# A change to a kernel

A Trainium2 kernel in raw Bass. Each change is traced through the code before it is run; then its result is given, and at the end why.

## The inputs

From the reference program:

~~~python
D_MODEL = 1024
BATCH = 1
SEQ = 256
DEPTH = 2
GRID_W = 64
CTX_LEN = 256
N_MIXERS = 3
CHUNK = 64
EPS = 1e-6
ALPHA = (2 * DEPTH) ** 0.25
BETA = (8 * DEPTH) ** -0.25
M_INNER = 2 * D_MODEL
M_HEADS = 4
M_DV = M_INNER // M_HEADS
M_DQK = M_DV // 2
M_CONV = 3
A_HEADS = 8
A_QLORA = 384
A_KVLORA = 256
A_DNOPE = 128
A_DROPE = 64
A_DV = 128
ROPE_BASE = 10000.0
Q_BLOCK = 128
G_HEADS = 4
G_DK = D_MODEL // (2 * G_HEADS)
G_DV = D_MODEL // G_HEADS
G_RANK = 16
G_TAU = 16.0
FFN_DIM = 2816
FFN_CONV = 3
D_MIX = D_MODEL
N_MIXERS_2 = 4
GROUP_W = D_MIX // N_MIXERS_2
N_PARTS = 10
D_IN = N_PARTS * GROUP_W
CONV_A_K = 31
DIFF_HEADS = 4
DIFF_DQK = GROUP_W // (2 * DIFF_HEADS)
DIFF_DV = 2 * DIFF_DQK
ROPE_HALF = DIFF_DQK // 2
CHUNK_2 = 128
SG_GROUPS = 4
SG_DIM = GROUP_W // SG_GROUPS
CONV_D_K = 3
D_FF = 4 * D_MODEL
_drawn_inputs = setup_inputs
def setup_inputs(seed=0):
    out = dict(first_inputs(seed))
    for name, value in second_inputs(seed + 1).items():
        if name != "x":
            out[name + "_2"] = value
    return out
def setup_inputs(seed=0):
    import zlib
    import numpy as np
    out = dict(_drawn_inputs(seed))
    spreads = {}
    factors = {'ada_b': 3.916,
     'ffn_conv_b': 8.0,
     'm_conv_b': 6.625,
     'm_norm_g': 8.0,
     'a_w_dq': 8.0,
     'a_q_norm': 8.0,
     'a_w_uq': 8.0,
     'a_w_dkv': 4.399,
     'a_kv_norm': 8.0,
     'a_w_ukv': 3.143,
     'a_w_out': 4.073,
     'conv_a_b_2': 8.0,
     'ln_a_g_2': 7.239,
     'ln_a_b_2': 64.0,
     'lam_q1_2': 3.938,
     'lam_k1_2': 5.672,
     'lam_q2_2': 8.0,
     'lam_k2_2': 8.0,
     'subln_g_2': 7.194,
     'sg_ln_g_2': 7.737,
     'sg_ln_b_2': 64.0,
     'sg_b_2': 7.562,
     'norm2_g_2': 3.477}
    for name, (base, spread) in spreads.items():
        noise = np.random.default_rng([zlib.crc32(name.encode()), seed]).standard_normal(out[name].shape)
        drawn = base * np.exp(spread * noise) if base else spread * noise
        out[name] = jnp.asarray(drawn.astype(out[name].dtype))
    for name, factor in factors.items():
        out[name] = (out[name] * factor).astype(out[name].dtype)
    return out
~~~

## The kernel

This version passes the check below. Parts that the changes do not touch are left out, as marked.

~~~python
import math
from contextlib import ExitStack
import numpy as np
import concourse.bass as bass
from concourse import mybir
F32 = mybir.dt.float32
F32R = mybir.dt.float32r
ALU = mybir.AluOpType
ACT = mybir.ActivationFunctionType
AX_X = mybir.AxisListType.X
P = 128
D = 1024
DT = D // P
CTX = 256
T = 512
LAT = slice(CTX, T)
# ... lines 17 to 19 left out
FFN_T = 22
MLA_H = 8
RING = 4
BANKS = 4
UNIT = 1024
LINE = 512
OFF_LINE = 16
LEAD = 2
CONV_TAPS = 11
ADA_LAYER = 6 * D // P
ADA0 = 2 * D // P
ADA_RING = 2
MLA_SCALE = 192 ** -0.5
DIFF_SCALE = 32 ** -0.5
# ... lines 34 to 40 stand in the diff
def rng(full):
    return slice(0, T) if full else LAT
def span(*starts, width=P):
    return np.concatenate([np.arange(s, s + width) for s in starts])
class Linear:
    def __init__(self, name, source, k_tiles, groups, full=True, token_major=False, freed_by="act", row0=0,
                 kc=None, order=None):
# ... lines 48 to 50 left out
        self.kc = kc or UNIT // self.width
# ... lines 52 to 72 left out
    both = [(k, j) for i in range(19) for k, j in ((i, 1), (12 + i, 0))]
# ... lines 74 to 83 left out
        for half in range(2):
# ... lines 85 to 111 left out
        for half in range(2):
# ... lines 113 to 141 left out
LIN, PHASES, UNITS, TILES, ADA_MACS = plan()
hid0 = {"f0": 0, "f1": 22, "g0": 44, "g1": 76}
def ada_conds(f):
    layer, m = divmod(f, ADA_LAYER)
# ... lines 146 to 176 left out
def two_stacks(nc, A):
    with ExitStack() as ctx:
        def sb(name, shape, dt=F32, stack=ctx, line=32):
            return stack.enter_context(nc.sbuf_tensor(name, shape, dt, align_bytes=line))
        sems = {}
        def sem(name):
            if name not in sems:
                sems[name] = ctx.enter_context(nc.semaphore(name))
            return sems[name]
        mod_dot = sb("mod_dot", [P, 2, 48, 2])
        ones = sb("ones", [P, P])
        ident = sb("ident", [P, P])
        vec1 = sb("vec1", [P, NV1])
        cond = sb("cond", [P, 2, 8, 2])
        mod = sb("mod", [P, 2, 48, 2])
        small = sb("small", [P, 64])
        eps = sb("eps", [P, 1])
        raw = sb("raw", [P, RING, UNIT], line=LINE)
        w_hi = sb("w_hi", [P, RING, UNIT], F32R)
        w_lo = sb("w_lo", [P, RING, UNIT], F32R)
        ada_ring = sb("ada_ring", [P, ADA_RING, D])
        ada_junk = sb("ada_junk", [P, D])
        crow = sb("crow", [P, 2, D])
# ... lines 200 to 202 left out
        xv = sb("xv", [P, 16 * T])
        X = xv[:, 0:8 * T].rearrange("p (t n) -> p t n", n=T)
        TMP = xv[:, 8 * T:16 * T].rearrange("p (t n) -> p t n", n=T)
        V = xv[:, :].rearrange("p (s e) -> p s e", e=4 * T)
        MEAN, RSTD = TMP[:, 6], TMP[:, 7]
        with ExitStack() as st:
            m_hi = sb("m_hi", [P, 16, T], F32R, st, LINE)
            with ExitStack() as inner:
                qk = sb("qk", [P, 16, T], F32, inner)
            hs = sb("hs", [P, 16, T], F32R, st)
            wgt = sb("wgt", [P, 8 * T], F32, st)
            rows = sb("rows", [P, T], F32, st)
            with ExitStack() as inner:
# ... lines 216 to 222 stand in the diff
        mneg = wgt[:, 3840:3872].rearrange("p (d b h) -> p d b h", d=2, b=4)
        floor = wgt[:, 3872:3904].rearrange("p (d b h) -> p d b h", d=2, b=4)
        den = wgt[:, 3904:3912].rearrange("p (d b) -> p d b", d=2)
        inv = wgt[:, 3912:3920].rearrange("p (d b) -> p d b", d=2)
        hsq = wgt[:, 3920:3924]
        hrs = wgt[:, 3924:3928]
        def hs_hi(i):
            return hs[:, hs_tile(i), :]
        def gated(h, b):
            if h % 2 == 0:
                return og[:, 12 + b, :]
# ... lines 234 to 245 left out
        with ExitStack() as st:
            vec2 = sb("vec2", [P, NV2], F32, st)
            h_hi = sb("h_hi", [P, 8, T], F32R, st, LINE)
            h_lo = sb("h_lo", [P, 8, T], F32R, st)
# ... lines 250 to 252 left out
            with ExitStack() as inner:
# ... lines 254 to 263 left out
                vm = sb("vm", [P, 4, D], F32, inner)
# ... lines 265 to 278 left out
        PS = ctx.enter_context(nc.psum_tensor("PS", [P, 8, T], F32))
# ... lines 280 to 285 left out
        def columns_at(tensor, i, full, cols=slice(0, T)):
            return tensor[:, i, cols] if full else packed(tensor, i)
        def SQ(n):
            return TMP[:, 4 + n % 2]
        def out_bank(h):
            return 7 if h == MLA_H - 1 else 2 + h % 2
        def turned_probs(h):
# ... lines 293 to 305 stand in the diff
                    sp.wait_ge(sem("w_split"), u - RING + 1)
                n = A["units_width"][u]
                sp.dma_start(raw[:, w_slot(u), 0:n], A["weights"][u, :, 0:n]).then_inc(sem(f"raw_in{w_slot(u)}"), 16)
                if u == 0:
                    for i in range(2):
                        sp.dma_start(MT[:, 4 * i:4 * i + 4, :], A["x0"][:, 4 * i:4 * i + 4, :]).then_inc(sem(f"x0_in{i}"), 16)
                while ada_out < len(ADA_MACS) and (ada_out < ADA_RING or ADA_MACS[ada_out - ADA_RING][0] + RING - 1 <= u):
                    if ada_out >= ADA_RING:
                        sp.wait_ge(sem("ada_mac"), ada_steps(ada_out - ADA_RING + 1))
                    slot = ada_out % ADA_RING
                    sp.dma_start(ada_ring[:, slot, :], A["ada"][ada_out]).then_inc(sem(f"ada_in{slot}"), 16)
                    ada_out += 1
            sp.wait_ge(sem("out_done"), 16)
        @block.gpsimd
        def _(pool):
            pool.wait_ge(sem("h_lo"), 8)
            for i, half in enumerate((h0_hi, h0_lo)):
                pool.dma_start(A["h0_spill"][:, 8 * i:8 * i + 8, :], half[:]).then_inc(sem("h0_out"), 16)
            pool.wait_ge(sem("up_c"), 16)
            pool.dma_start(gate_w[:], A["gate_w"]).then_inc(sem("gate_w_in"), 16)
            pool.wait_ge(sem("h0_out"), 32)
            last = LIN["qk"].u0 + 28
            for c in range(4):
                _, _, _, what, value = UNITS[last + c]
                pool.wait_ge(sem(what), value)
                pool.dma_start(m_hi[:, 4 * c:4 * c + 4, :], A["h0_spill"][:, 4 * c:4 * c + 4, :]).then_inc(sem(f"h0_in{c}"), 16)
            for h in range(NH):
                for i in range(8):
                    d, b = divmod(i, 4)
                    pool.wait_ge(sem("expw"), 8 * h + i + 1)
                    lo, hi = w_span(b)
                    if (d, b) == (1, 1):
                        ap, at = WD[:, d, lo + P:hi], 0
                    else:
                        ap, at = WD[:, d, hi - CTX:hi], (b % 2) * P
# ... lines 341 to 345 left out
            pool.dma_start(X[:, :, :], A["x0"]).then_inc(sem("x_in"), 16)
            pool.wait_ge(sem("ada_mac"), ada_steps(BLOCK_MACS))
            pool.dma_start(crow[:].rearrange("p v k -> p (v k)"), A["crow"][1:2, :].broadcast_to([P, 2 * D])).then_inc(sem("crow_in1"), 16)
            pool.wait_ge(sem("tile_done"), LIN["dkv"].t0)
            pool.dma_start(vec2[:], A["vec2"]).then_inc(sem("vec2_in"), 16)
            pool.dma_start(arope[:], A["arope"]).then_inc(sem("arope_in"), 16)
            pool.dma_start(arot[:], A["arot"]).then_inc(sem("arope_in"), 16)
            pool.wait_ge(sem("h_lo"), 8 * 3)
            pool.dma_start(X[:, :, 0:CTX], A["ctx2"]).then_inc(sem("ctx2_in"), 16)
            for l in range(2):
                pool.wait_ge(sem("tile_done"), LIN["zg1" if l else "kv0"].t0)
                for name, dst, src in (("drope", drope, A["drope"]), ("drot", drot, A["drot"]), ("sgw", sgw, A["sgw"][l])):
                    pool.dma_start(dst[:], src).then_inc(sem("mix_in"), 16)
                for g in range(4):
                    pool.dma_start(sgb[64 * (g % 2):64 * (g % 2) + 64, g // 2, :],
                                   A["sgb"][l, g:g + 1, :].broadcast_to([64, P])).then_inc(sem("mix_in"), 16)
            pool.wait_ge(sem("final"), 8)
            pool.dma_start(A["out"], X[:, :, LAT]).then_inc(sem("out_done"), 16)
        @block.tensor
# ... lines 365 to 385 stand in the diff
                    pe.wait_ge(sem(what), value)
                r = rng(ph.full)
                for g in range(FRONT.get(name, 0), len(ph.groups)):
                    for c, ks in enumerate(ph.chunks):
                        u = ph.u0 + g * ph.nch + c
                        s = w_slot(u)
                        pe.wait_ge(sem("w_split"), u + 1)
                        for m in range(ph.tpg):
                            t = ph.t0 + g * ph.tpg + m
                            if c == 0 and t >= BANKS:
                                freed, n = TILES[t - BANKS]
                                pe.wait_ge(sem(f"free_{freed}"), n)
                            for kk, k in enumerate(ks):
                                if each and g == 0 and m == 0:
                                    pe.wait_ge(sem(each[0]), each[1] + k + 1)
                                if ph.token_major:
                                    at = slice(kk * ph.width, (kk + 1) * ph.width)
                                    pairs = [(hi(k)[:, m * P:(m + 1) * P], w_hi[:, s, at]),
                                             (hi(k)[:, m * P:(m + 1) * P], w_lo[:, s, at]),
                                             (lo(k)[:, m * P:(m + 1) * P], w_hi[:, s, at])]
                                    out = PS[:, t % BANKS, 0:ph.width]
                                else:
                                    at = slice(kk * ph.width + m * P, kk * ph.width + (m + 1) * P)
                                    pairs = [(w_hi[:, s, at], hi(k)), (w_hi[:, s, at], lo(k)), (w_lo[:, s, at], hi(k))]
                                    out = PS[:, t % BANKS, r]
                                for i, (a, b) in enumerate(pairs):
                                    mm = pe.matmul(out, a, b, start=(k == 0 and i == 0),
                                                   stop=(k == ph.k_tiles - 1 and i == 2))
                            if c == ph.nch - 1:
                                mm.then_inc(sem("tile_done"), 1)
                            elif m == ph.tpg - 1:
                                mm.then_inc(sem("unit_used"), 1)
                        if between:
                            between(g, c)
                    if behind:
                        behind(g)
            def front(names, hi, lo, each):
                r = rng(LIN[names[0]].full)
                parts = [(LIN[name], g, m) for name in names for g in range(FRONT[name]) for m in range(LIN[name].tpg)]
                def products(ph, g, m, k):
                    t, c = ph.t0 + g * ph.tpg + m, k // ph.kc
                    u = ph.u0 + g * ph.nch + c
                    if m == 0 and k % ph.kc == 0:
                        pe.wait_ge(sem("w_split"), u + 1)
                    if k == 0 and t >= BANKS:
                        freed, n = TILES[t - BANKS]
                        pe.wait_ge(sem(f"free_{freed}"), n)
                    at = k % ph.kc * ph.width + m * P
                    w = (w_hi[:, w_slot(u), at:at + P], w_lo[:, w_slot(u), at:at + P])
                    for i, (a, b) in enumerate(((w[0], hi(k)), (w[0], lo(k)), (w[1], hi(k)))):
                        mm = pe.matmul(PS[:, t % BANKS, r], a, b, start=(k == 0 and i == 0), stop=(k == 7 and i == 2))
                    if k == 7:
                        mm.then_inc(sem("tile_done"), 1)
                    elif m == ph.tpg - 1 and k % ph.kc == ph.kc - 1:
                        mm.then_inc(sem("unit_used"), 1)
                for k in range(OUTER):
                    pe.wait_ge(sem(each[0]), each[1] + k + 1)
                    for ph, g, m in parts:
                        products(ph, g, m, k)
                for ph, g, m in parts:
                    for k in range(OUTER, 8):
                        if (ph, g, m) == parts[0]:
                            pe.wait_ge(sem(each[0]), each[1] + k + 1)
                        products(ph, g, m, k)
# ... lines 450 to 459 left out
            def keep_busy(n, bank=7):
                for _ in range(n):
                    pe.matmul(PS[:, bank, LAT][:, 0:P], ones[:], ones[:], start=True, stop=True)
            def residual_product(name, hi, lo, full, mean, **more):
                r = rng(full)
                if mean:
                    n, width = nln[0], T if full else CTX
                    def first_sum(g):
                        if g == 1:
                            pe.wait_ge(sem("tiles_added"), nacc[0] + 1)
                            pe.matmul(PS[:, 4, r], ones[:], MEAN[:, r], start=True, stop=True).then_inc(sem("shift_sum"), 1)
                    linear(name, hi, lo, behind=first_sum, **more)
# ... lines 472 to 475 left out
                    pe.matmul(PS[:, 4, r], ones[:], MEAN[:, r], start=True, stop=False)
# ... lines 477 to 479 left out
                    pe.matmul(PS[:, 5, r], ones[:], RSTD[:, r], start=True, stop=False)
                    pe.wait_ge(sem("free_dve"), LIN[name].free0 + 8)
                    pe.matmul(PS[:, 4, r], ones[:], X[:, 7, r], start=False, stop=True).then_inc(sem("xsum"), 1)
                    pe.wait_ge(sem("sq_made"), nsq[0])
                    pe.matmul(PS[:, 5, r], ones[:], SQ(nsq[0] - 1)[:, 0:width], start=False, stop=True).then_inc(sem("sq_used"), 1)
                else:
                    linear(name, hi, lo, **more)
# ... lines 487 to 490 left out
                    pe.matmul(PS[:, 5, r], ones[:], RSTD[:, r], start=True, stop=True).then_inc(sem("xsum"), 1)
                if name != "g1out1":
                    keep_busy(({True: 14, False: 8} if mean else {True: 14, False: 7})[full])
            pe.wait_ge(sem("cond"), 1)
            first_modulation()
            h0 = (lambda k: h0_hi[:, k, :], lambda k: h0_lo[:, k, :])
            mx = (lambda k: m_hi[:, k, :], lambda k: m_lo[:, k, :])
            heads = (hs_hi, lambda k: m_lo[:, k, :])
# ... lines 499 to 505 stand in the diff
                for k in range(16):
                    w = slice(k * 16, (k + 1) * 16)
                    for i, (a, b) in enumerate(((gate_hi, m_hi), (gate_hi, m_lo), (gate_lo, m_hi))):
                        mm = pe.matmul(PS[0:16, 4, :], a[:, w], b[:, k, :], start=(k == 0 and i == 0), stop=(k == 15 and i == 2))
                mm.then_inc(sem("gate_mm"), 1)
            def gate_rows():
                pe.wait_ge(sem("gate_all"), 1)
                for q in range(4):
                    at = 8 * (q % 2) + 4 * (q // 2)
                    pe.matmul(PS[0:4, 4 + q, :], ident[0:16, at:at + 4], gate_all[:], start=True, stop=True)\
                        .then_inc(sem("gate_rows"), 1)
            def gate_columns():
                pe.wait_ge(sem("gate_m"), 1)
                pe.wait_ge(sem("gate_pre"), 4)
                for i in range(4):
                    for b in range(4):
                        at = 16 * i + 4 * b
                        mm = pe.transpose(PS[:, 4, at:at + 4], gates[:, 2 + i, b * P:(b + 1) * P], ident[0:4, 0:4])
# ... lines 524 to 531 left out
            keep_busy(18)
            linear("qk", *mx, each=("xc_lo", 0), behind=behind_qk)
            def gate_tile(h, b):
                ph, n = LIN["og"], 4 * h + b
# ... lines 536 to 564 left out
            def turn_weights(h):
                for b in range(4):
# ... lines 567 to 570 left out
                    lo, _ = w_span(b)
# ... lines 572 to 596 left out
            pe.wait_ge(sem("free_act"), LIN["qk"].free0 + 16)
# ... lines 598 to 683 left out
            for l in range(2):
# ... lines 685 to 727 left out
                def keys_and_values():
                    pe.wait_ge(sem("free_act"), zp.free0)
                    pe.wait_ge(sem("lam_prod"), l + 1)
                    pe.matmul(PS[:, 6, 0:2], ones[0:32, :], small[0:32, 48:50], start=True, stop=True).then_inc(sem("lam_mm"), 1)
# ... lines 732 to 869 left out
        def _(act):
            nsplit, nsq, nsd, chain = [0], [0], [0], [0]
            def split_to(n):
                while nsplit[0] < min(n, len(UNITS)):
                    u = nsplit[0]
                    s, w = w_slot(u), A["units_width"][u]
                    act.wait_ge(sem(f"raw_in{s}"), 16 * (u // RING + 1))
                    if u >= RING:
                        act.wait_ge(sem(UNITS[u - RING][3]), UNITS[u - RING][4])
                    act.activation(w_hi[:, s, 0:w], raw[:, s, 0:w], ACT.Copy).then_inc(sem("w_hi"), 1)
                    nsplit[0] += 1
# ... lines 881 to 888 left out
            def square(ap, width, bias=0.0):
                if nsq[0] >= 2:
                    act.wait_ge(sem("sq_used"), nsq[0] - 1)
                act.activation(SQ(nsq[0])[:, 0:width], ap, ACT.Square, bias=bias).then_inc(sem("sq_made"), 1)
                nsq[0] += 1
            def root(ap, bank, cols, count, xsum=None):
                if xsum:
                    act.wait_ge(sem("xsum"), xsum)
                else:
                    act.wait_ge(sem("sq_used"), nsq_after[nsd[0]])
                nsd[0] += 1
# ... lines 900 to 921 stand in the diff
                act.wait_ge(sem(f"crow_in{blk}"), 16)
                act.activation(crow[:].rearrange("p v k -> p (v k)"), crow[:].rearrange("p v k -> p (v k)"),
                               ACT.Silu).then_inc(sem("crow"), 1)
                act.preload_act_table_set(LN_EXP)
            def silu_xc(i):
                act.wait_ge(sem("free_dve"), LIN["up"].free0 + i + 1)
                act.activation(qk[:, i, :], MT[:, i % 4, :], ACT.Silu).then_inc(sem("up_c"), 1)
            def up(i, t):
# ... lines 930 to 933 left out
            phase("up", up)
# ... lines 935 to 945 left out
            ph = LIN["qk"]
            for i in range(16):
                act.activation(m_hi[:, i, :], qk[:, i, :], ACT.Copy).then_inc(sem("xc_hi"), 1)
                if i % 4 == 3:
                    split_to(ph.u0 + LEAD + i // 4 + 1)
            def q_or_k(i, t):
# ... lines 952 to 954 left out
                act.activation(qk[:, i, :], PS[:, t % BANKS, :], ACT.Copy, scale=1.0 if i < 8 else 1.0 / 16)\
                    .then_inc(sem("free_act"), 1)
                if i == 5:
# ... lines 958 to 960 left out
                    act.activation(gates[:, 4:6, :], gates[:, 4:6, :], ACT.Ln, bias=1.0).then_inc(sem("gate_ln"), 1)
# ... lines 962 to 965 left out
                if i == 13:
                    act.wait_ge(sem("gcol_t"), 1)
                    act.activation(wgt[:, 3872:3904], PS[:, 4, 32:64], ACT.Exp, scale=-1.0).then_inc(sem("floor"), 1)
            phase("qk", q_or_k)
            def sigmoid(h, b):
# ... lines 971 to 975 left out
                act.wait_ge(sem("tile_done"), LIN["og"].t0 + n + 1)
                act.activation(gated(h, b), PS[:, 6 + n % 2, :], ACT.Sigmoid).then_inc(sem("free_act"), 1)
            def decays(h):
                for i in range(8):
                    d, b = divmod(i, 4)
                    lo, hi = w_span(b)
# ... lines 982 to 997 left out
            def head_norm(h):
                act.wait_ge(sem("hrs"), h + 1)
                for b in range(4):
                    act.activation(gated(h, b), gated(h, b), ACT.Identity, scale=hrs[:, b:b + 1]).then_inc(sem("hs_norm"), 1)
            def head_hi(h, banks):
                for e in range(4):
# ... lines 1004 to 1006 left out
                    act.activation(hs_hi(i), PS[:, banks[e], :], ACT.Identity, scale=vec1[:, g:g + 1]).then_inc(sem("hs_hi"), 1)
            og = LIN["og"]
            for h in range(NH):
# ... lines 1010 to 1017 left out
                for b in range(4):
                    lo, hi = w_span(b)
                    act.activation(WD[:, 0, lo:hi], WD[:, 0, lo:hi], ACT.Identity, scale=inv[:, 0, b:b + 1]).then_inc(sem("wscale"), 1)
# ... lines 1021 to 1034 left out
            def centred(name, full, n, following=None):
# ... lines 1036 to 1049 left out
                act.activation(TMP[:, 1, r], PS[:, 4, r], ACT.Square, scale=1.0 / D).then_inc(sem("d2"), 1)
                act.wait_ge(sem("lvar"), n + 1)
                nsd[0] += 1
                act.activation(RSTD[:, r], RSTD[:, r], ACT.Ln, bias=eps[:]).then_inc(sem("var"), 1)
                act.wait_ge(sem("var"), nsd[0])
                act.activation(RSTD[:, r], RSTD[:, r], ACT.Exp, scale=-0.5).then_inc(sem("rstd"), 1)
            def h_tiles(n_h, full, chunk, par, following=None):
                for t in range(8):
                    if following and t == 2:
                        split_to(LIN[following].u0 + RING)
                    act.wait_ge(sem("h_made"), 8 * n_h + t + 1)
                    for i, (c, v) in enumerate(halves(full)):
                        ins = act.activation(columns_at(h_hi, t, full, c), TMP[:, t % 4, c], ACT.Identity,
                                             bias=mod[:, par, 8 * chunk + t, v:v + 1])
                    ins.then_inc(sem("h_hi"), 1)
# ... lines 1065 to 1069 left out
            def residual_bias(n, t, cols, bias):
                act.wait_ge(sem("xn"), 8 * n + t + 1)
                act.activation(X[:, t, cols], X[:, t, cols], ACT.Identity, bias=bias).then_inc(sem("xb"), 1)
            def conv_ffn(tag, full, n):
                r = rng(full)
                for half in range(2):
                    ph = LIN[f"{tag}in{half}"]
                    split_to(ph.u0 + ph.nch + LEAD)
                    for f in range(11):
                        act.wait_ge(sem("free_dve"), ph.free0 + 2 * f + 1)
                        act.activation(TMP[:, 2 + f % 2, r], TMP[:, f % 2, r], ACT.Silu).then_inc(sem("sg"), 1)
# ... lines 1081 to 1089 left out
            def mlp(tag, full):
                r = rng(full)
                for half in range(2):
                    ph = LIN[f"{tag}in{half}"]
                    base = hid0[tag] + 16 * half
                    def hi(i):
# ... lines 1096 to 1119 left out
            for t in range(2):
                act.wait_ge(sem("free_act"), LIN["dkv"].free0 + t + 1)
                square(ckv[:, t, :], T)
            def c_hi(i):
                act.wait_ge(sem("c_made"), i + 1)
                dst, src = (ckv_hi[:, i, :], ckv[:, i, :]) if i < 2 else (cq_hi[:, i - 2, :], cq[:, i - 2, :])
                act.activation(dst, src, ACT.Copy).then_inc(sem("c_hi"), 1)
# ... lines 1127 to 1141 left out
            def att_copy(i):
# ... lines 1143 to 1145 left out
                dst = turned_probs(i // 2).rearrange("p a (b q) -> p (a b) q", q=CTX)[:, :, (i % 2) * P:(i % 2 + 1) * P]
# ... lines 1147 to 1152 left out
            for i in range(16):
                act.wait_ge(sem("att_nb"), i + 1)
                c = ATT_COL[i % 3]
                act.activation(TMP[:, ATT_TMP[i % 3], :], PS[:, ATT_BANK[i % 3], :], ACT.Exp, bias=small[:, c:c + 1], scale=MLA_SCALE,
                               accum_out=small[:, c + 1:c + 2]).then_inc(sem("att_e"), 1)
# ... lines 1158 to 1190 left out
            for l in range(2):
# ... lines 1192 to 1194 left out
                if l:
                    phase("zg1", copy_to(lambda i: z[:, (0, 2, 1, 3)[i], LAT], False))
                    for j in range(2):
                        act.wait_ge(sem("free_act"), LIN["zg1"].free0 + 2 * j + 2)
# ... lines 1199 to 1213 left out
                def exponentials(i):
# ... lines 1215 to 1217 left out
                    for x in range(len(blocks)):
                        for j in range(2):
                            e, cols = len(blocks) * j + x, slice(x * CTX, x * CTX + T // len(blocks))
                            ins = act.activation(probs[:, i % 2, j, cols], PS[:, 2 + j, cols], ACT.Exp, bias=small[:, c + 4 + e:c + 5 + e], scale=DIFF_SCALE,
                                                 accum_out=small[:, c + 8 + e:c + 9 + e])
                    ins.then_inc(sem("att_e"), 1)
                def first_scaled(i):
# ... lines 1225 to 1227 left out
                    for x in range(nb):
                        ap = probs[:, i % 2, 0, x * CTX:x * CTX + T // nb]
                        ins = act.activation(ap, ap, ACT.Identity, scale=small[:, c + 12 + x:c + 13 + x])
                    ins.then_inc(sem("att_sc"), 1)
                def root_ln(ap, bank, count):
                    act.wait_ge(sem("sq_used"), nsq_after[nsd[0]])
                    nsd[0] += 1
                    act.activation(ap, PS[:, bank, r], ACT.Ln, scale=1.0 / count, bias=eps[:]).then_inc(sem("var"), 1)
                def root_exp(ap, k):
                    act.wait_ge(sem("var"), k)
                    act.activation(ap, ap, ACT.Exp, scale=-0.5).then_inc(sem("rstd"), 1)
# ... lines 1239 to 1244 left out
                for at, i in enumerate(Z_STEPS[l]):
# ... lines 1246 to 1255 left out
                    if i == 0:
# ... lines 1257 to 1261 left out
                        act.activation(small[:, 50:52], PS[:, 6, 0:2], ACT.Exp).then_inc(sem("lam_exp"), 1)
# ... lines 1263 to 1273 left out
                    if i == 12:
                        act.wait_ge(sem("st_t"), l + 1)
                        for k in (range(2) if full else range(1, 2)):
                            ins = act.activation(stok[:, 2 * k:2 * k + 2, :].rearrange("p s e -> p (s e)"),
                                                 PS[:, 4 + k, :], ACT.Copy)
                        ins.then_inc(sem("stok"), 1)
# ... lines 1280 to 1319 left out
                for j in range(2):
# ... lines 1321 to 1323 left out
                    act.activation(TMP[:, (5 + j) % 4, r], conv[:, j, r], ACT.Silu, bias=vec2[:, b:b + 1],
                                   scale=vec2[:, g:g + 1]).then_inc(sem("conv_y"), 1)
# ... lines 1326 to 1334 left out
        def _(dve):
            nstep = [0]
            nsplit, nvar, chain, nmean, ny, natt, nmod = [0], [0], [0], [0], [0], [0], [0]
            dve.memset(eps[:], EPS).then_inc(sem("eps"), 1)
            def split_to(n):
                while nsplit[0] < min(n, len(UNITS)):
                    u = nsplit[0]
                    s, w = w_slot(u), A["units_width"][u]
                    dve.wait_ge(sem("w_hi"), u + 1)
                    dve.tensor_tensor(w_lo[:, s, 0:w], raw[:, s, 0:w], w_hi[:, s, 0:w].bitcast(F32), ALU.subtract)\
                        .then_inc(sem("w_split"), 1)
                    nsplit[0] += 1
                    for i, (at, f) in enumerate(ADA_MACS):
                        if at == u:
                            modulation_unit(i, f)
            def modulation_unit(n, f):
                layer, m = divmod(f, ADA_LAYER)
                dve.wait_ge(sem(f"ada_in{n % ADA_RING}"), 16 * (n // ADA_RING + 1))
                dve.wait_ge(sem("crow"), layer // 2 + 1)
# ... lines 1354 to 1356 left out
                for v in range(nv):
                    dve.scalar_tensor_tensor(out=ada_junk[:] if v < nv - 1 else w, in0=w, scalar=1.0, in1=crow[:, v, :],
                                             op0=ALU.mult, op1=ALU.mult, accum_out=mod_dot[:, layer % 2, m, v:v + 1])\
# ... lines 1360 to 1375 left out
                dve.wait_ge(sem("rstd"), nvar[0])
            def mean(count, cols):
                nmean[0] += 1
                dve.wait_ge(sem("xsum"), nmean[0])
                dve.tensor_scalar(MEAN[:, cols], PS[:, 4, cols], 1.0 / count, None, ALU.mult).then_inc(sem("dve_chain"), 1)
                dve.wait_ge(sem("dve_chain"), chained())
            def modulation(layer, lo, hi, nv=2, gains=()):
# ... lines 1383 to 1391 stand in the diff
                    sums = mod_dot[:, par, lo:hi, 0:nv]
                bias = vec[:, at + lo:at + hi].rearrange("p (m v) -> p m v", v=1).broadcast_to([P, hi - lo, nv])
                dve.tensor_tensor(mod[:, par, lo:hi, 0:nv], sums, bias, ALU.add).then_inc(sem("mod_read"), 1)
                nmod[0] += 1
                dve.wait_ge(sem("mod_read"), nmod[0])
                for chunk in (1, 4):
                    if lo <= 8 * chunk < hi:
                        scale = mod[:, par, 8 * chunk:8 * chunk + 8, 0:nv]
                        dve.tensor_scalar(scale, scale, 1.0, None, ALU.add).then_inc(sem("dve_chain"), 1)
                        dve.wait_ge(sem("dve_chain"), chained())
                        if gains:
                            g = gains[chunk // 3]
                            gain = vec2[:, g:g + 8].rearrange("p (m v) -> p m v", v=1).broadcast_to([P, 8, nv])
                            dve.tensor_tensor(scale, scale, gain, ALU.mult).then_inc(sem("dve_chain"), 1)
                            dve.wait_ge(sem("dve_chain"), chained())
            def affine(par, chunk, col, nv):
                scale, shift = (mod[:, par, 8 * c:8 * c + 8, 0:nv] for c in (chunk + 1, chunk))
                gain, bias = (vec1[:, V1[name] + col:V1[name] + col + 8] for name in ("ln_g", "ln_b"))
                wide = lambda v: v.rearrange("p (m v) -> p m v", v=1).broadcast_to([P, 8, nv])
                part = small[:, 24:24 + 8 * nv].rearrange("p (m v) -> p m v", v=nv)
                for out, a, b, op in ((part, scale, wide(bias), ALU.mult), (shift, shift, part, ALU.add),
                                      (scale, scale, wide(gain), ALU.mult)):
                    dve.tensor_tensor(out, a, b, op).then_inc(sem("dve_chain"), 1)
                    dve.wait_ge(sem("dve_chain"), chained())
                for at, v in ((24, gain), (32, bias)):
                    dve.tensor_scalar(small[:, at:at + 8], v, ALPHA, None, ALU.mult).then_inc(sem("dve_chain"), 1)
# ... lines 1418 to 1427 stand in the diff
                        dve.wait_ge(sem("first_dot"), 2 * m + v)
                    dve.scalar_tensor_tensor(out=w if v else ada_junk[:], in0=w, scalar=1.0, in1=crow[:, v, :],
                                             op0=ALU.mult, op1=ALU.mult, accum_out=mod_dot[:, 0, 8 + m, v:v + 1])\
                        .then_inc(sem("first_dot"), 1)
            dve.wait_ge(sem("first_dot"), 16)
            def first_lo(t):
# ... lines 1434 to 1451 stand in the diff
            def segments(ap):
                return ap.rearrange("p (s n) -> p s n", n=CTX)
            def conv3(dst, src, taps, bias=None, last=None):
                d, s = segments(dst), segments(src)
                if bias is not None:
                    dve.tensor_scalar(dst, src, taps[1], bias, ALU.mult, ALU.add).then_inc(sem("dve_chain"), 1)
                    dve.wait_ge(sem("dve_chain"), chained())
                else:
                    dve.tensor_scalar(dst, src, taps[1], None, ALU.mult).then_inc(sem("dve_chain"), 1)
# ... lines 1461 to 1464 left out
                ins = dve.scalar_tensor_tensor(out=d[:, :, 0:CTX - 1], in0=s[:, :, 1:], scalar=taps[2],
                                               in1=d[:, :, 0:CTX - 1], op0=ALU.mult, op1=ALU.add)
                if last:
                    ins.then_inc(sem(last), 1)
                else:
                    ins.then_inc(sem("dve_chain"), 1)
# ... lines 1471 to 1473 left out
            def up(i, t):
# ... lines 1475 to 1478 left out
                if i == 0:
                    dve.wait_ge(sem("h_lo"), 8)
                if i - 3 > 0:
                    dve.wait_ge(sem("up_c"), i - 3)
                taps = [col(vec1, V1["m_conv_w"] + 16 * k + i) for k in range(3)]
                conv3(MT[:, i % 4, :], PS[:, b, :], taps, col(vec1, V1["m_conv_b"] + i), last="free_dve")
            phase("up", up)
# ... lines 1486 to 1551 left out
            def head_weights(h):
                for i in range(8):
                    d, b = divmod(i, 4)
                    lo, hi = w_span(b)
# ... lines 1556 to 1571 left out
                for b in range(4):
                    lo, hi = w_span(b)
                    first = P if b == 1 else 0
                    dve.wait_ge(sem("wscale"), 4 * h + b + 1)
                    dve.scalar_tensor_tensor(out=WD[:, 0, lo + first:hi], in0=WD[:, 1, lo + first:hi], scalar=inv[:, 1, b:b + 1],
                                             in1=WD[:, 0, lo + first:hi], op0=ALU.mult, op1=ALU.add).then_inc(sem("wsum"), 1)
            def head_gated(h):
                for b in range(4):
                    dve.wait_ge(sem("pv"), 4 * h + b + 1)
                    dve.wait_ge(sem("free_act"), LIN["og"].free0 + 4 * h + b + 1)
# ... lines 1582 to 1601 left out
            def residual(name, full, par, chunk, adds=None):
# ... lines 1603 to 1630 left out
                def evacuate(i, t):
# ... lines 1632 to 1640 left out
                    for c, v in halves(full):
                        ins = dve.scalar_tensor_tensor(out=X[:, i, c], in0=PS[:, t % BANKS, c], scalar=scalar(par, chunk, i, v),
                                                       in1=X[:, i, c], op0=ALU.mult, op1=ALU.add)
                    ins.then_inc(sem("free_dve"), 1)
# ... lines 1645 to 1666 left out
            def h_tiles(n_h, full, par, chunk, n_ln=None, following=None):
                def lo(t):
                    dve.wait_ge(sem("h_hi"), 8 * n_h + t + 1)
                    for c, v in halves(full):
                        ins = dve.scalar_tensor_tensor(out=columns_at(h_lo, t, full, c), in0=TMP[:, t % 4, c], scalar=scalar(par, chunk, t, v),
                                                       in1=columns_at(h_hi, t, full, c).bitcast(F32), op0=ALU.add, op1=ALU.subtract)
                    ins.then_inc(sem("h_lo"), 1)
                for t in range(8):
                    if t >= 4:
                        dve.wait_ge(sem("h_lo"), 8 * n_h + t - 3)
                    if n_ln is not None:
                        dve.wait_ge(sem("xd"), 8 * n_ln + t + 1)
                    for c, v in halves(full):
                        ins = dve.scalar_tensor_tensor(out=TMP[:, t % 4, c], in0=X[:, t, c], scalar=scalar(par, chunk + 1, t, v),
                                                       in1=RSTD[:, c], op0=ALU.mult, op1=ALU.mult)
                    ins.then_inc(sem("h_made"), 1)
# ... lines 1683 to 1707 left out
            def conv_ffn(tag, layer, full):
                r = rng(full)
                for half in range(2):
                    ph = LIN[f"{tag}in{half}"]
                    base = hid0[tag] + 11 * half
                    def lo(f):
# ... lines 1714 to 1717 left out
                    for f in range(11):
# ... lines 1719 to 1721 left out
                        bias = col(vec1, V1["ffn_conv_b"] + layer * FFN_T + tile)
# ... lines 1723 to 1742 left out
            h_tiles(1, True, 0, 3, 0, "f0in0")
# ... lines 1744 to 1749 left out
            h_tiles(2, True, 1, 0, 1, "dkv")
# ... lines 1751 to 1754 left out
            def c_lo(i):
                dve.wait_ge(sem("c_hi"), i + 1)
                dst, src, hi = (ckv_lo, ckv, ckv_hi) if i < 2 else (cq_lo, cq, cq_hi)
                j = i if i < 2 else i - 2
                dve.tensor_tensor(dst[:, j, :], src[:, j, :], hi[:, j, :].bitcast(F32), ALU.subtract).then_inc(sem("c_lo"), 1)
# ... lines 1760 to 1794 left out
            def mla_probs(i):
                c, slot = ATT_COL[i % 3], ATT_TMP[i % 3]
                dve.wait_ge(sem("att_e"), i + 1)
                dve.reciprocal(small[:, c + 3:c + 4], small[:, c + 1:c + 2]).then_inc(sem("dve_chain"), 1)
# ... lines 1799 to 1805 left out
            for i in range(17):
                if i < 16:
                    c = ATT_COL[i % 3]
                    dve.wait_ge(sem("att_s"), i + 1)
                    dve.tensor_reduce(small[:, c + 2:c + 3], PS[:, ATT_BANK[i % 3], :], AX_X, ALU.max).then_inc(sem("dve_chain"), 1)
# ... lines 1811 to 1851 left out
            def mlp(tag, full, par):
                r = rng(full)
                for half in range(2):
                    name = f"{tag}in{half}"
                    base = hid0[tag] + 16 * half
                    def lo(i):
# ... lines 1858 to 1871 left out
            for l in range(2):
# ... lines 1873 to 1892 left out
                def convolve(count):
                    for _ in range(min(count, len(taps))):
                        k, j = taps.pop(0)
                        dst, src = segments(conv[:, j, r]), glu[:, j, seqs, k:k + CTX]
                        w = col(vec2, V2["conv_a_w_2"] + (31 * l + k) * 2 + j)
                        if k == 0:
                            ins = dve.tensor_scalar(dst, src, w, col(vec2, V2["conv_a_b_2"] + 2 * l + j), ALU.mult, ALU.add)
                        else:
                            dve.wait_ge(sem("tap"), 60 * l + last[j])
                            ins = dve.scalar_tensor_tensor(out=dst, in0=src, scalar=w, in1=dst, op0=ALU.mult, op1=ALU.add)
# ... lines 1903 to 1916 left out
                    dve.tensor_scalar(small[:, 53:54], small[:, 52:53], -lam_init, None, ALU.add).then_inc(sem("lam"), 1)
# ... lines 1918 to 1920 left out
                    dve.wait_ge(sem("lam"), l + 1)
# ... lines 1922 to 1936 left out
                def differences(i):
# ... lines 1938 to 1940 left out
                    for x in range(nb):
                        p0, p1 = (probs[:, i % 2, j, x * CTX:x * CTX + T // nb] for j in range(2))
                        ins = dve.scalar_tensor_tensor(out=p0, in0=p1, scalar=small[:, c + 12 + nb + x:c + 13 + nb + x], in1=p0,
# ... lines 1944 to 1981 left out
                for at, i in enumerate(Z_STEPS[l]):
# ... lines 1983 to 2028 left out
                    if i == 13:
# ... lines 2030 to 2032 left out
                        for j in range(2):
                            dve.wait_ge(sem("sg_mm"), 2 * l + j + 1)
                            bias = sgb[:, j, :].rearrange("p (c q) -> p c q", c=1).broadcast_to([P, n // P, P])
# ... lines 2036 to 2100 left out
def kernel(**inputs):
# ... lines 2102 to 2114 left out
    shift, scale = a["ada_w"][0][:, :D], a["ada_w"][0][:, D:2 * D]
    ada0 = np.concatenate([part.reshape(4, 2, P, UNIT).transpose(0, 2, 1, 3).reshape(4, P, 2 * UNIT)
# ... lines 2117 to 2119 left out
    cond = np.stack([np.stack([a["c" + s].reshape(8, P), a["c_ctx" + s].reshape(8, P)]) for s in ("", "_2")])
# ... lines 2121 to 2148 left out
    A = {"units_width": widths}
    in_map = {}
    for name, array in arrays.items():
        in_map[f"in_{name}"] = array
        A[name] = nc.dram_tensor(f"in_{name}", array.shape, F32, kind="ExternalInput").ap()
    A["h0_spill"] = nc.dram_tensor("h0_spill", (P, 16, T), F32R, kind="Internal").ap()
    A["out"] = nc.dram_tensor("out_0", (P, 8, CTX), F32, kind="ExternalOutput").ap()
# ... lines 2156 to 2158 left out
~~~

## The check

Each version is built for the chip and then run in the instruction-level simulator with its race detector on. The run must end, and the outputs must be finite and agree with the reference within bounds. A version can fail by a data race, a semaphore race, a deadlock, NaN or inf, wrong values, a read of memory that it has not written, or a refusal by the build. The simulator fills memory that was never written with NaN and refuses most reads of bytes that still belong to an earlier tile.

## Change 1, to the kernel above

~~~diff
--- before.py
+++ after.py
@@ -34,7 +34,7 @@
 ADA_PACE = {"og": (1, 1), "up": (0, 1), "v": (1, 1), "qk": (1, 1), "mo": (1, 1), "f1": (0, 1), "z0": (0, 1), "z1": (0, 1),
             "g0out0": (1, 1), "kv0": (0, 1), "f0out0": (1, 1), "dq": (0, 1), "uqn": (0, 1),
             "uqr": (0, 1), "aout": (0, 1), "ukv": (1, 1), "g0out1": (1, 1)}
-FRONT = {"f0in0": 2, "dkv": 1, "dkr": 1, "wo0": 2, "wo1": 2, "zg1": 2, "kv0": 2, "g0in0": 2, "g1in0": 2}
+FRONT = {"up": 1, "f0in0": 2, "dkv": 1, "dkr": 1, "wo0": 2, "wo1": 2, "zg1": 2, "kv0": 2, "g0in0": 2, "g1in0": 2}
 OUTER = 6
 def halves(full):
     return [(slice(0, CTX), 1), (LAT, 0)] if full else [(LAT, 0)]
@@ -216,7 +216,6 @@
                 m_lo = sb("m_lo", [P, 16, T], F32R, inner, LINE)
             with ExitStack() as inner:
                 og = sb("og", [P, 16, T], F32, inner)
-        cond_row = og[0:1, 0:4, :].rearrange("p t n -> p (t n)")
         shift_row = og[0:2, 8:10, :].rearrange("p t n -> p (t n)")
         MT = wgt[:, :].rearrange("p (t n) -> p t n", n=T)
         WD = wgt[:, 0:3072].rearrange("p (d n) -> p d n", d=2)
@@ -293,13 +292,18 @@
             return ckv if h % 2 else TMP[:, 2:4, :]
         @block.sync
         def _(sp):
-            for name, tile in (("cond", cond[:]), ("ones", ones[:]), ("ident", ident[:]), ("vec1", vec1[:]),
-                               ("bg", small[0:4, 0:4]), ("lam", small[0:32, 56:64])):
-                sp.dma_start(tile, A[name]).then_inc(sem("consts_in"), 16)
-            sp.dma_start(cond_row, A["crow"][0:1, :]).then_inc(sem("crow_in0"), 16)
-            for i in (4, 0, 5, 1, 6, 2, 7, 3):
-                dst = (xv[:] if i < 4 else qk[:].rearrange("p t n -> p (t n)"))[:, (i % 4) * 2 * UNIT:(i % 4 + 1) * 2 * UNIT]
-                sp.dma_start(dst, A["ada0"][i]).then_inc(sem(f"ada0_in{i}"), 16)
+            sp.dma_start(cond[:], A["cond"]).then_inc(sem("cond_in"), 16)
+            sp.dma_start(crow[:].rearrange("p v k -> p (v k)"), A["crow"][0:1, :].broadcast_to([P, 2 * D])).then_inc(sem("crow_in0"), 16)
+            for i in range(4):
+                pair = slice(i * 2 * UNIT, (i + 1) * 2 * UNIT)
+                sp.dma_start(qk[:].rearrange("p t n -> p (t n)")[:, pair], A["ada0"][4 + i]).then_inc(sem(f"scale_in{i}"), 16)
+                for k in (2 * i, 2 * i + 1):
+                    sp.dma_start(xv[:, k * UNIT:(k + 1) * UNIT], A["ada0"][i][:, (k % 2) * UNIT:(k % 2 + 1) * UNIT])\
+                        .then_inc(sem(f"shift_in{k}"), 16)
+                if i == 0:
+                    for name, tile in (("ones", ones[:]), ("ident", ident[:]), ("vec1", vec1[:]), ("bg", small[0:4, 0:4]),
+                                       ("lam", small[0:32, 56:64])):
+                        sp.dma_start(tile, A[name]).then_inc(sem("consts_in"), 16)
             ada_out = 0
             for u in range(len(UNITS)):
                 if u >= RING:
@@ -365,21 +369,20 @@
         def _(pe):
             nsq, ncall, nacc, nln = [0], [0], [0], [0]
             def first_modulation():
-                pe.wait_ge(sem("crow_in0"), 16)
-                for q in range(4):
-                    mm = pe.matmul(PS[:, q, :], ones[0:1, :], cond_row[:, q * T:(q + 1) * T], start=True, stop=True)
-                mm.then_inc(sem("crow_mm"), 1)
                 for k in range(8):
-                    pe.wait_ge(sem(f"ada0_in{k // 2}"), 16)
+                    pe.wait_ge(sem(f"shift_in{k}"), 16)
                     for half in range(2):
                         at = k * UNIT + half * T
                         mm = pe.matmul(PS[0:2, 4 + half, :], cond[:, 0, k, :], xv[:, at:at + T], start=(k == 0), stop=(k == 7))
                         if k == 7:
                             mm.then_inc(sem("shift_mm"), 1)
-                for m in range(8):
-                    pe.wait_ge(sem("shift_row"), m // 4 + 1)
-                    mm = pe.transpose(PS[:, 7, 2 * m:2 * m + 2], shift_row[:, m * P:(m + 1) * P], ident[0:2, 0:2])
-                mm.then_inc(sem("ada_sum"), 1)
+                pe.wait_ge(sem("consts_in"), 80)
+                for half in range(2):
+                    pe.wait_ge(sem("shift_row"), half + 1)
+                    for m in range(4 * half, 4 * half + 4):
+                        mm = pe.transpose(PS[:, 7, 2 * m:2 * m + 2], shift_row[:, m * P:(m + 1) * P], ident[0:2, 0:2])
+                    mm.then_inc(sem("ada_sum"), 1)
+                keep_busy(14)
             def linear(name, hi, lo, ready=(), each=None, behind=None, between=None):
                 ph = LIN[name]
                 for what, value in ready:
@@ -499,7 +502,8 @@
             hx = lambda full: (lambda k: columns_at(h_hi, k, full), lambda k: columns_at(h_lo, k, full))
             hl = (lambda k: h_hi[:, k, LAT], lambda k: h_lo[:, k, LAT])
             hid = lambda full: (lambda k: columns_at(hid_hi, k, full), lambda k: columns_at(hid_lo, k, full))
-            linear("up", *h0, each=("h_lo", 0))
+            front(("up",), *h0, ("h_lo", 0))
+            linear("up", *h0)
             linear("v", *mx, each=("up_lo", 0))
             def gate_products():
                 pe.wait_ge(sem("gate_wlo"), 1)
@@ -900,22 +904,29 @@
                 act.activation(ap, PS[:, bank, cols], ACT.Ln, scale=1.0 / count, bias=eps[:]).then_inc(sem("var"), 1)
                 act.wait_ge(sem("var"), nsd[0])
                 act.activation(ap, ap, ACT.Exp, scale=-0.5).then_inc(sem("rstd"), 1)
-            act.wait_ge(sem("consts_in"), 96)
-            act.wait_ge(sem("eps"), 1)
+            act.wait_ge(sem("cond_in"), 16)
             act.activation(cond[:].rearrange("p a b c -> p (a b c)"), cond[:].rearrange("p a b c -> p (a b c)"),
                            ACT.Silu).then_inc(sem("cond"), 1)
-            act.wait_ge(sem("crow_mm"), 1)
-            for q in range(4):
-                ins = act.activation(crow[:, q // 2, (q % 2) * T:(q % 2 + 1) * T], PS[:, q, :], ACT.Silu)
-            ins.then_inc(sem("crow"), 1)
+            act.wait_ge(sem("crow_in0"), 16)
+            act.activation(crow[:].rearrange("p v k -> p (v k)"), crow[:].rearrange("p v k -> p (v k)"), ACT.Silu)\
+                .then_inc(sem("crow"), 1)
+            split_to(1)
             for half in range(2):
                 act.wait_ge(sem("shift_mm"), half + 1)
                 act.activation(shift_row[:, half * T:(half + 1) * T], PS[0:2, 4 + half, :], ACT.Copy).then_inc(sem("shift_row"), 1)
-            split_to(1)
             for t in range(8):
-                act.wait_ge(sem("h_made"), t + 1)
+                if t % 2:
+                    act.wait_ge(sem(f"x0_in{t // 4}"), 16)
+                    act.wait_ge(sem("mod_read"), 2 + t // 4)
+                    for c, v in halves(True):
+                        ins = act.activation(MT[:, t, c], MT[:, t, c], ACT.Identity, bias=mod[:, 0, t, v:v + 1],
+                                             scale=mod[:, 0, 8 + t, v:v + 1])
+                    ins.then_inc(sem("odd_made"), 1)
+                    act.wait_ge(sem("odd_made"), t // 2 + 1)
+                else:
+                    act.wait_ge(sem("h_made"), t + 2)
                 act.activation(h0_hi[:, t, :], MT[:, t, :], ACT.Copy).then_inc(sem("h_hi"), 1)
-                if t == 3:
+                if t == 2:
                     split_to(2)
             split_to(RING)
             def silu_rows(blk):
@@ -1383,9 +1394,9 @@
                 par = layer % 2
                 vec, at = (vec1, V1["ada_b"]) if layer < 2 else (vec2, V2["ada_b_2"])
                 at += 48 * par
-                if layer == 0 and lo == 0:
-                    dve.wait_ge(sem("ada_sum"), 1)
-                    sums = PS[:, 7, 0:2 * hi].rearrange("p (m v) -> p m v", v=2)
+                if layer == 0 and hi <= 8:
+                    dve.wait_ge(sem("ada_sum"), hi // 4)
+                    sums = PS[:, 7, 2 * lo:2 * hi].rearrange("p (m v) -> p m v", v=2)
                 else:
                     if nstep[0]:
                         dve.wait_ge(sem("ada_mac"), nstep[0])
@@ -1418,10 +1429,9 @@
                     dve.wait_ge(sem("dve_chain"), chained())
             def scalar(par, chunk, t, v):
                 return mod[:, par, 8 * chunk + t, v:v + 1]
-            dve.wait_ge(sem("cond"), 1)
             dve.wait_ge(sem("crow"), 1)
             for m in range(8):
-                dve.wait_ge(sem(f"ada0_in{4 + m // 2}"), 16)
+                dve.wait_ge(sem(f"scale_in{m // 2}"), 16)
                 w = qk[:].rearrange("p t n -> p (t n)")[:, m * UNIT:(m + 1) * UNIT]
                 for v in range(2):
                     if m + v:
@@ -1434,18 +1444,22 @@
                 dve.wait_ge(sem("h_hi"), t + 1)
                 dve.tensor_tensor(h0_lo[:, t, :], MT[:, t, :], h0_hi[:, t, :].bitcast(F32), ALU.subtract)\
                     .then_inc(sem("h_lo"), 1)
+            dve.wait_ge(sem("consts_in"), 80)
             modulation(0, 8, 16)
             split_to(1)
-            modulation(0, 0, 8)
-            for t in range(8):
+            modulation(0, 0, 4)
+            for t in range(0, 8, 2):
+                if t == 4:
+                    modulation(0, 4, 8)
                 if t % 4 == 0:
                     dve.wait_ge(sem(f"x0_in{t // 4}"), 16)
                 for c, v in halves(True):
                     ins = dve.tensor_scalar(MT[:, t, c], MT[:, t, c], scalar(0, 1, t, v), scalar(0, 0, t, v), ALU.mult, ALU.add)
-                ins.then_inc(sem("h_made"), 1)
+                ins.then_inc(sem("h_made"), 2)
                 if t:
                     first_lo(t - 1)
-                if t == 4:
+                first_lo(t)
+                if t == 2:
                     split_to(2)
             first_lo(7)
             split_to(RING)
~~~

### Trace

1. Hunks in order.
- `FRONT` gains `"up": 1`.
- `cond_row` goes. `shift_row` stays in `og`.
- SP: `cond` gets `cond_in`. `crow` is loaded by broadcast under `crow_in0`. Scale weights go to `qk` (`scale_in0..3`) and shift weights to `xv` (`shift_in0..7`). Five constants share `consts_in`.
- PE: the four `crow` matmuls go. Transposes into bank 7 come in two halves, followed by `keep_busy(14)`.
- PE: `up` starts through `front`.
- ACT: the `consts_in` and `eps` waits go, `crow` gets an in-place Silu, and ACT makes the odd tiles of `MT`.
- DVE: `modulation` reads bank 7 in two column halves, the `cond` wait goes, even tiles increment `h_made` by 2, and `first_lo` is regrouped.

2. Loads. For i=0, `A["ada0"][0]` columns 0:1024 go to `xv` 0:1024 and 1024:2048 to `xv` 1024:2048. For i=3, k=6,7 fill 6144:8192. PE reads `k * UNIT + half * T` after `shift_in{k}`, so every byte has its own wait. Scale pair i covers `qk` from 2048*i, and DVE unit m waits `scale_in{m // 2}`; m=7 waits `scale_in3`, which covers 6144:8192. The old placement had the same addresses.

3. Is `consts_in` 80 the full count? The DMAs are ones, ident, vec1, bg and lam, so 5*16=80. PE waits 80 before `ident` and before `keep_busy` reads `ones`. DVE waits 80 before `modulation(0, 8, 16)` reads `vec1`. ACT has no direct wait, but its first `h_made` wait follows the DVE wait, and the Silu and shift copies before it use no constant. `eps` is the first DVE instruction, and the DVE queue is strict FIFO; ACT's later uses follow DVE-signalled work.

4. `crow`: SP writes [P, 2D] under `crow_in0`, ACT waits 16, applies Silu and signals `crow`, and DVE waits 1. The layout "p (v k)" matches the old copies (q//2 is v, q%2 the half). `cond` is still awaited by PE before `first_modulation`, and DVE does not read it in the printed lines. Both removed waits are therefore accounted for. The reload by Pool waits for `ada_mac` steps, as before.

5. `modulation` calls. (0,8,16) raises `mod_read` to 1, then adds 1.0 to chunk 1 and waits on the chain. (0,0,4) waits `ada_sum` 1, reads columns 0:8 as [P,4,2], and raises `mod_read` to 2. (0,4,8) waits `ada_sum` 2, reads columns 8:16, and raises it to 3. For lo=4, hi=8 the test 4<=8<8 is false, so scale is not incremented twice. ACT waits 2 for t=1,3 and 3 for t=5,7. The chunk-1 increment finished before the second `mod_read`. Any other `mod_read` wait in omitted lines cannot be judged.

6. Tile hand-off by hand.
- t=0: DVE raises `h_made` to 2. ACT waits 2 and copies, and `h_hi` becomes 1. DVE `first_lo(0)` passes.
- ACT t=1: it waits `x0_in0` and `mod_read` 2, writes `MT[1]`, awaits `odd_made` 1 and copies, so `h_hi` is 2.
- DVE t=2: `h_made` is 4, then `first_lo(1)` and `first_lo(2)`. ACT at t=2 waits 4. Both engines then call `split_to(2)`, ACT's `w_hi` coming first.
- t=4: DVE does the second modulation, awaits `x0_in1`, and `h_made` is 6.
- t=6: `h_made` is 8; ACT t=7 and `first_lo(7)` close at `h_lo` 8.
No cycle appears. Later `8 * n_h + t + 1` waits keep their base of 8.

7. Is an increment of 2 from a compute instruction legal? The Trainium skill's overview page lists compute semaphores as incrementing by 1. It reports no refusal of a larger value. The count itself is sound, so this leaves a small build risk.

8. The identity form on ACT takes `[P,1]` bias and scale from `mod`, which the ScalarE description allows. `odd_made` separates ACT's write from its own read. DVE reads odd `MT` only after `h_hi`.

9. `front(("up",), *h0, ("h_lo", 0))`: for k=0..5 it waits `h_lo` k+1 and works all tiles of group 0; for k=6,7 the first tile waits `h_lo` 7 and 8. `unit_used` and `tile_done` come in the same chunk and tile order as in `linear`. `linear` then starts at group 1 and needs no `each`, since `h_lo` 8 was met. The group-0 tiles are below `BANKS` as long as `tpg` is at most 4; that definition is left out. Ring units are split by ACT and DVE `split_to(RING)`, not awaiting group 1.

10. Does early writing of `h0_hi` hurt? It now may precede the second half of the `shift_row` transposes. PE finished every shift matmul before `ada_sum` 1, so `xv` is free. The storage of `h0_hi` is in omitted lines; overlap with `og` tiles 8:10 is not shown.

11. Bank 7. Who writes it while DVE reads it? PE's first half ends with `mm.then_inc(sem("ada_sum"), 1)`, then PE waits only for `shift_row` 2 and transposes into `PS[:, 7, 8:16]`. DVE, having seen `ada_sum` 1, reads `PS[:, 7, 0:8]` in `modulation(0, 0, 4)`. `shift_row` 2 comes from ACT, which does not wait for that read. These two accesses share all four quadrants of bank 7 and nothing orders them.

12. Next comes `keep_busy(14)`, with default `bank=7`. It writes `PS[:, 7, 256:384]` on all 128 partitions, starting right after `ada_sum` 2, with no wait. DVE's read of columns 8:16 in `modulation(0, 4, 8)` waits only for `ada_sum` 2, so it too is unordered with the 14 matmuls. The old code went from one transpose group to banks 0 to 3, leaving bank 7 quiet.

13. Do disjoint columns save it? `start=True` clears written-bits and leaves the data of columns 0:16, so values stay right by bytes. The PSUM page, however, says a TensorE write and a VectorE read in one bank and quadrant collide even at disjoint columns, and must be guarded by bank. No byte overlaps, so a detector that works by bytes alone would stay silent. The check names a bank conflict as a data race.

14. Weighing: counts, constants, tile hand-off and ring order hold. The one fault on the printed lines is the unordered PE write against DVE read in bank 7, first with the second transposes, then with `keep_busy`. The increment by 2 is a lesser risk. The forecast is a data race by bank conflict, tempered by whether the detector reports disjoint columns of a bank.

Verdict before the run: it fails with a data race (chance of passing: 47 in 100).

### Result

The version failed with a data race.

~~~text
PsumBankConflict: PSUM bank conflict (core 0): PE WRITE(PS) and the earlier DVE READ(PS) both use PSUM bank 7, partitions 0-31, and nothing orders them: the earlier instruction is DVE instruction #21 and engine PE is only synchronized with DVE instructions through #0.
Prior Instruction I-18057 : DVE TensorTensor wait:S[ada_sum]>=1 out=[dt.float32@mod_set:[[192, 128], [1, 8]]] in=[dt.float32@PS_set+3584:[[4096, 128], [1, 8]], dt.float32@vec1_set:[[421, 128], [1, 4], [0, 2]]] op=AluOpType.add  update:S[mod_read]++1
Current Instruction I-1474 :  PE Matmult wait:S[shift_row]>=2 out=[dt.float32@PS_set+3592:[[4096, 128], [1, 2]]] in=[dt.float32@ident_set:[[128, 2], [1, 2]], dt.float32@og_set+4608:[[8192, 2], [1, 128]]] start_tensor_calc=True stop_tensor_calc=True is_transpose=True tile_size=(32, 128) tile_position=(0, 0) 
~~~

## Trying a fix

Steps 11 and 12 found it: DVE #21 reads PS+3584, bank 7 column 0, while PE's I-1474 writes PS+3592, column 8, after only `shift_row` 2. Separate banks suffice: bank 6 for the second half, and bank 5, already released by `shift_row` 2, for `keep_busy`.

~~~diff
--- before.py
+++ after.py
@@ -381,7 +381,7 @@
                     pe.wait_ge(sem("shift_row"), half + 1)
                     for m in range(4 * half, 4 * half + 4):
-                        mm = pe.transpose(PS[:, 7, 2 * m:2 * m + 2], shift_row[:, m * P:(m + 1) * P], ident[0:2, 0:2])
+                        mm = pe.transpose(PS[:, 7 - half, 2 * m:2 * m + 2], shift_row[:, m * P:(m + 1) * P], ident[0:2, 0:2])
                     mm.then_inc(sem("ada_sum"), 1)
-                keep_busy(14)
+                keep_busy(14, bank=5)
             def linear(name, hi, lo, ready=(), each=None, behind=None, between=None):
                 ph = LIN[name]
@@ -1397,5 +1397,5 @@
                 if layer == 0 and hi <= 8:
                     dve.wait_ge(sem("ada_sum"), hi // 4)
-                    sums = PS[:, 7, 2 * lo:2 * hi].rearrange("p (m v) -> p m v", v=2)
+                    sums = PS[:, 7 - lo // 4, 2 * lo:2 * hi].rearrange("p (m v) -> p m v", v=2)
                 else:
                     if nstep[0]:
~~~

DVE reads bank 7 after `ada_sum` 1 and bank 6 after `ada_sum` 2, with no later PE write to either until `up` has consumed `h_lo`. ACT's bank 5 read precedes `shift_row` 2, so the 14 fillers are ordered. No count or allocation changes. What remains is a hidden second fault, such as an overlap of `h0_hi` with `shift_row` in left-out lines. A pass is likely. Chance of passing: 84 in 100.

The patched version passed the check.

The pass confirms the split over banks 7, 6 and 5 in the simulator; the patched version was not run on a chip. It cures the fault: no PE write shares a bank with an open DVE read. No wait is added and no part of the change is given up; PE uses one more bank here, bank 6, since its shift matmuls already wrote bank 5. No run tested the `keep_busy(14, bank=5)` hunk alone.

## Why change 1 failed

The deciding rule, from the PSUM page of the Trainium skill and the message, goes by bank and quadrant, so disjoint columns are no defence. Before the change all eight transposes preceded the single `ada_sum`, and PE's next PSUM write, in `up`, waited for `h_lo`, which lies behind DVE's read. On a chip, the page reports `PSUM_COLLISION`, status 1004, and wrong read data when two such accesses overlap in time. Whether they overlap here was not run.

The trace in hindsight. The forecast was right, by the real cause, and step 11 decided it. One sentence is false: step 13 says that the check names a bank conflict as a data race, while the printed check lists a data race and names no bank conflict; only the result shows that the two are counted as one. Step 12 named a second fault, `keep_busy(14)` in bank 7 against the read after `ada_sum` 2. The message does not show it, and the patched version sends that filler to bank 5. The result settles step 13's doubt: the detector reports disjoint columns of one bank. The pass settles for the simulator the increment by 2 in step 7, the possible `og` overlap in step 10, which rested on left-out storage lines, and the unseen `tpg` in step 9.

To carry over. When one group of PSUM writes with one semaphore is split so that a reader starts after the first part, check that the later writes, and any filler matmuls with a default bank, wait for that reader or use another bank, or other 32-partition quadrants of the same bank. Disjoint columns alone are not enough.
